# A change to a kernel

A Trainium2 kernel in Tile for eight cores. Each change is traced through the code before it is run; then its result is given, and at the end why.

## The inputs

From the reference program:

~~~python
D_MODEL = 1024
BATCH = 1
SEQ = 1024
DEPTH = 1
N_META = 16
BLOCK = 128
WINDOW = 128
N_PAD = BLOCK - N_META
ROPE_THETA = 10000.0
SWA_HEADS = 8
SWA_KV_HEADS = 2
SWA_HEAD_DIM = 64
MLA_HEADS = 4
MLA_Q_RANK = 256
MLA_KV_RANK = 256
MLA_NOPE_DIM = 128
MLA_ROPE_DIM = 64
MLA_V_DIM = 128
SWA_Q_COLS = SWA_HEADS * SWA_HEAD_DIM
SWA_KV_COLS = SWA_KV_HEADS * SWA_HEAD_DIM
MLA_OUT_COLS = MLA_HEADS * MLA_V_DIM
D_MIX = SWA_Q_COLS + MLA_OUT_COLS
IN_SPLITS = (SWA_Q_COLS, SWA_Q_COLS + SWA_KV_COLS, SWA_Q_COLS + 2 * SWA_KV_COLS,
             SWA_Q_COLS + 2 * SWA_KV_COLS + MLA_Q_RANK,
             SWA_Q_COLS + 2 * SWA_KV_COLS + MLA_Q_RANK + MLA_KV_RANK)
IN_COLS = SWA_Q_COLS + 2 * SWA_KV_COLS + MLA_Q_RANK + MLA_KV_RANK + MLA_ROPE_DIM
N_GROUPS = 4
EXPERTS_PER_GROUP = 8
N_EXPERTS = N_GROUPS * EXPERTS_PER_GROUP
TOP_K = 2
D_EXPERT = 256
LN_EPS = 1e-5
RMS_EPS = 1e-6
ALPHA = (2.0 * DEPTH) ** 0.25
BETA = (8.0 * DEPTH) ** -0.25
NEG = -1e30
~~~

The reference program's inputs, by name, type and shape, before any split over the cores:

~~~text
x: bfloat16 [1, 1024, 1024]
meta_tokens: bfloat16 [16, 1024]
ln_in_g: bfloat16 [1024]
ln_in_b: bfloat16 [1024]
w_in: bfloat16 [1, 1024, 1344]
swa_sinks: bfloat16 [1, 8]
mla_q_norm_g: bfloat16 [1, 256]
mla_w_uq: bfloat16 [1, 256, 768]
mla_kv_norm_g: bfloat16 [1, 256]
mla_w_ukv: bfloat16 [1, 256, 1024]
swa_out_norm_g: bfloat16 [1, 512]
mla_out_norm_g: bfloat16 [1, 512]
w_o: bfloat16 [1, 1024, 1024]
ln1_g: bfloat16 [1, 1024]
ln1_b: bfloat16 [1, 1024]
moe_w_group: bfloat16 [1, 1024, 4]
moe_b_group: bfloat16 [1, 4]
moe_w_router: bfloat16 [1, 1024, 32]
moe_b_router: bfloat16 [1, 32]
moe_w_gate: bfloat16 [1, 32, 1024, 256]
moe_w_up: bfloat16 [1, 32, 1024, 256]
moe_w_down: bfloat16 [1, 32, 256, 1024]
ln2_g: bfloat16 [1, 1024]
ln2_b: bfloat16 [1, 1024]
~~~

## The kernel

This version passes the check below. Parts that the changes do not touch are left out, as marked.

~~~python
import math
import numpy as np
import ml_dtypes
from contextlib import ExitStack
from concourse import mybir
import concourse.bass as bass
from concourse.libnrt import CoreAddress, get_dma_mask_from_physical
from concourse.replica_groups import logical_to_physical_core_id
BF = mybir.dt.bfloat16
F32 = mybir.dt.float32
U32 = mybir.dt.uint32
OP = mybir.AluOpType
AF = mybir.ActivationFunctionType
AX = mybir.AxisListType
G = [list(range(8))]
C8 = ("core_a", "core_b", "hbm")
ALPHA = 2.0 ** 0.25
AH = 1.1875
LN_EPS = 1e-5
RMS_EPS = 1e-6
NEG = -1e30
CAP = 128
NROW = 8 * CAP
NK = NROW // 128
NT = 5
ACT_ONEHOT = (3,)
def input_shard_spec():
    return {
        "x": (None, C8, None),
        "moe_w_gate": (None, C8, None, None),
        "moe_w_up": (None, C8, None, None),
        "moe_w_down": (None, C8, None, None),
    }
def _tables():
    inv = 10000.0 ** (-np.arange(0, 64, 2, dtype=np.float32) / 64)
    i = np.arange(128)
    sc = np.float32(192 ** -0.5)
    def cs(pos):
        a = pos.astype(np.float32)[:, None] * inv[None, :]
        return np.cos(a).astype(np.float32), np.sin(a).astype(np.float32)
    cm, sm = cs(np.arange(16))
# ... lines 42 to 45 left out
    for r in range(8):
# ... lines 47 to 61 left out
        if r == 0:
            j = np.arange(128)
            prev = (j[None, :] < 16) & (j[None, :] + 112 > i[:, None])
        else:
            prev = i[None, :] > i[:, None]
        own = i[None, :] <= i[:, None]
# ... lines 68 to 88 left out
def send_to(arm, home, src=None):
    node = arm.node_id_4 if arm is not None else 0
    to = logical_to_physical_core_id(home, node)
    me = int(arm) % 128 if arm is not None else logical_to_physical_core_id(src, node)
    return CoreAddress.from_physical(to), get_dma_mask_from_physical(me, to)
def kernel(tc, ins, outs):
    nc = tc.nc
    V, S, P, T, SY = nc.vector, nc.scalar, nc.gpsimd, nc.tensor, nc.sync
# ... lines 97 to 102 left out
    with es:
        p1 = es.enter_context(tc.tile_pool(name="p1", bufs=1))
        p3 = es.enter_context(tc.tile_pool(name="p3", bufs=2))
        p2 = es.enter_context(tc.tile_pool(name="p2", bufs=2))
        psb = es.enter_context(tc.tile_pool(name="psb", bufs=2, space=bass.MemoryType.PSUM))
        pss = es.enter_context(tc.tile_pool(name="pss", bufs=4, space=bass.MemoryType.PSUM))
        dp = es.enter_context(tc.tile_pool(name="dp", bufs=1, space=bass.MemoryType.DRAM))
# ... lines 110 to 113 left out
        def t(shape, dt, name):
            if name in shared:
                return p1.tile(shape, dt, name=name, tag=shared[name])
            if name in ("h1p", "t1", "h2p", "t2", "lnx_xh", "hres2", "xr"):
                return p3.tile(shape, dt, name=name, tag="w4")
            return p1.tile(shape, dt, name=name)
        def big():
            return psb.tile([128, 1024], F32, tag="big", name="big")
        def sm():
            return pss.tile([128, 512], F32, tag="sm", name="sm")
        def smb():
            return pss.tile([128, 1024], BF, tag="sm", name="smb")
        ET = mybir.EngineType
        with tc.manual_schedule(engines={ET.PE, ET.DVE, ET.Activation, ET.Pool, ET.SP}):
# ... lines 128 to 141 left out
            def row(n):
                return ins[n][:] if len(ins[n].shape) == 1 else ins[n][0]
            def vec_load(dst, rows, base, eng):
                o = 0
                for n, k in rows:
                    eng.dma_start(dst[o:o + k, :], row(n).rearrange("(k p) -> k p", p=128))
                    voff[n] = base + o
                    o += k
# ... lines 150 to 172 left out
            def rows_bc(dst, n):
                SY.dma_start(dst, row(n).unsqueeze(0).to_broadcast([128, dst.shape[1]]))
# ... lines 175 to 214 left out
            def vec_T(src, n, b):
                vps = smb()
                T.transpose(vps[:, 0:n], src[:], ident[0:n, 0:n])
                V.tensor_copy(vT[:, b:b + n], vps[:, 0:n])
            def vcol(n, k):
                return vT[:, voff[n] + k:voff[n] + k + 1]
            def rsqrt(out, in_ap, mul, eps, n):
                tmp = p2.tile([128, 1], F32, tag="rs_tmp", name="rs_tmp")
                k = 0 if eps == LN_EPS else 1
                S.activation(tmp[0:n], in_ap, AF.Sqrt, bias=epst[0:n, k:k + 1], scale=mul)
                V.reciprocal(out, tmp[0:n])
            def ln_stats(src, n, nm, st=None):
                if st is None:
                    st = t([128, 2, 6], F32, nm + "_st")
                    for k in range(2):
                        V.bn_stats(st[0:n, k], src[0:n, k * 512:(k + 1) * 512])
                mv = t([128, 2], F32, nm + "_mv")
                V.bn_aggr(mv[0:n], st[0:n])
                r = t([128, 1], F32, nm + "_r")
                rsqrt(r[0:n], mv[0:n, 1:2], 1.0, LN_EPS, n)
                return mv, r
            hT = t([128, 2, 8, 144], BF, "hT")
            XC, MC = slice(0, 128), slice(128, 144)
            def ln_scale(src, n, nm, mv, r):
                xh = t([n, 1024], F32, nm + "_xh")
                for i in range(2):
                    V.tensor_scalar(xh[:, i * 512:(i + 1) * 512], src[:, i * 512:(i + 1) * 512], mv[0:n, 0:1], r[0:n],
                                    OP.subtract, OP.mult)
                return xh
            def nat(ps, cols, n, lo, w, split=2, part=None, ks=(0, 8)):
                last = split * 8 - 1
                for i in range(split * 8):
                    if (part is None or i // 8 == part) and ks[0] <= i % 8 < ks[1]:
                        T.matmul(ps[0:n, 0:w], hT[:, i // 8, i % 8, cols], w_in[:, i % 8, lo:lo + w], start=(i == 0), stop=(i == last))
                return ps
            def rope_nat(src, n, H, c_, s_, tag):
                ta = p2.tile([128, H, 2, 32], F32, tag="wa", name=tag + "a")
                tb = p2.tile([128, H, 2, 32], F32, tag="wb", name=tag + "b")
                sv = src.rearrange("p (h t c) -> p h t c", t=2, c=32)
                cb_ = c_.unsqueeze(1).unsqueeze(1).to_broadcast([n, H, 2, 32])
                sb_ = s_.unsqueeze(1).to_broadcast([n, H, 32])
                V.tensor_tensor(ta[0:n], sv, cb_, OP.mult)
                V.scalar_tensor_tensor(tb[0:n, :, 0], sv[:, :, 1], -1.0, sb_, OP.mult, OP.mult)
                V.tensor_tensor(tb[0:n, :, 1], sv[:, :, 0], sb_, OP.mult)
                return ta, tb
            PP = t([128, 4 * 1152 + 4 * 9 * 128], BF, "PP")
# ... lines 261 to 264 left out
            def ssq_of(ps, n, w, tag):
                junk = p2.tile([128, 512], BF, tag="sg", name="junk")
                ssq = t([128, 1], F32, tag + "_ssq")
                S.activation(junk[0:n, 0:w], ps, AF.Square, accum_out=ssq[0:n])
                rr = t([128, 1], F32, tag + "_rr")
                rsqrt(rr[0:n], ssq[0:n], 1.0 / w, RMS_EPS, n)
                return rr
            def ssq_part(ps, w, tag):
                junk = p2.tile([128, 512], BF, tag="sg", name="junk")
                ssq = t([128, 2], F32, tag + "_ss2")
                S.activation(junk[:, 0:w], ps, AF.Square, accum_out=ssq[:, 0:1])
                S.activation(ssq[:, 1:2], ssq[:, 0:1], AF.Sqrt, bias=epst[:, 1:2], scale=1.0 / w)
                return ssq[:, 1:2]
# ... lines 278 to 285 left out
            def fill(n, w=512):
                for _ in range(n):
                    T.matmul(fd[:, 0:w], zt[:, 0:128], zt[:, 0:w], start=True, stop=True, skip_group_check=True)
# ... lines 289 to 310 left out
            GRP = [(V, 0, 4), (V, 4, 5), (S, 5, 8)]
            NV = 5
# ... lines 313 to 322 left out
            def h_part(dst):
                for (eng, a, b), ps in zip(GRP, lnT):
                    for k in range(a, b):
                        src = ps[:, (k - a) * 128:(k - a + 1) * 128]
                        if eng is V:
                            V.tensor_scalar(dst[:, k], src, vcol("ln_in_g", k), vcol("ln_in_b", k), OP.mult, OP.add)
                        else:
                            S.activation(dst[:, k], src, AF.Identity, bias=vcol("ln_in_b", k), scale=vcol("ln_in_g", k))
            h_part(hT[:, 0, :, XC])
# ... lines 332 to 367 left out
            def ka_rope(dst, c):
                V.tensor_tensor(ka1[:, c], kar[:, c], cosT[:, c], OP.mult)
                V.tensor_tensor(ka2[:, c], pr[:, c], sinT[:, c], OP.mult)
                V.tensor_tensor(dst, ka1[:, c], ka2[:, c], OP.add)
# ... lines 372 to 383 left out
            cqn = p2.tile([128, 256], F32, tag="sg", name="cqn")
# ... lines 385 to 408 left out
            SC = 192 ** -0.5
# ... lines 410 to 413 left out
            def q_nope(a):
                qn = sm()
                for h in range(2):
                    for i in range(4):
                        T.matmul(qn[:, h * 128:(h + 1) * 128], w_uq[:, i % 2, (2 * a + h) * 192:(2 * a + h) * 192 + 128], cqT[:, i // 2, i % 2],
                                 start=(i == 0), stop=(i == 3))
                qns.append(qn[:, 0:256].rearrange("p (h q) -> p h q", h=2))
                S.copy(qnT[:, 0, 2 * a:2 * a + 2], qns[a])
            def q_nope_lo(a):
                hh = slice(2 * a, 2 * a + 2)
                V.tensor_tensor(qnT[:, 1, hh], qns[a], qnT[:, 0, hh], OP.subtract)
# ... lines 425 to 448 left out
            def q_lat(k):
                for h in range(4):
                    for i in range(2):
                        T.matmul(qls[k][:, h * 128:(h + 1) * 128], wukT[:, h, k], qnT[:, i, h], start=(i == 0), stop=(i == 1))
# ... lines 453 to 462 left out
            def swa_q_mm(k0, k1):
                for k in range(k0, k1):
                    T.matmul(qps, hT[:, 0, k, XC], w_in[:, k, 0:512], start=(k == 0), stop=(k == 7))
# ... lines 466 to 470 left out
            def meta_rows():
                rmk_j = p2.tile([128, 512], BF, tag="sg", name="junk")
                S.activation(rmk_j[0:16, 0:256], mkv[0:16, 0:256], AF.Square, accum_out=rmk[0:16, 0:1])
                P.tensor_scalar(rmk[0:16, 1:2], rmk[0:16, 0:1], 1.0 / 256, RMS_EPS, OP.mult, OP.add)
                P.tensor_tensor(rmk[0:16, 0:1], rmk[0:16, 1:2], mhalf[0:16], OP.pow)
                ta, tb = rope_nat(mkv[0:16, 320:384], 16, 1, cosM, sinM, "kr")
                V.tensor_tensor(krm[0:16, 0:64], ta[0:16].rearrange("p h t c -> p h (t c)"), tb[0:16].rearrange("p h t c -> p h (t c)"), OP.add)
                S.activation(meta_kv[0:16], mkv[0:16, 0:256], AF.Copy, scale=rmk[0:16, 0:1])
                S.copy(every[0:16, 0, 768:896], mkv[0:16, 384:512])
                ka_rope(every[:, 0, 640:656], MC)
                S.activation(act0[:], epst[:, 0:1], AF.Exp)
# ... lines 482 to 488 left out
            def meta_T():
                tpm = smb()
                for c, src in enumerate((meta_kv[:, 0:128], meta_kv[:, 128:256], krm)):
                    T.transpose(tpm[:, c * 128:(c + 1) * 128], src, ident)
                V.tensor_copy(meta_kvT[:], tpm[:, 0:384].rearrange("p (c q) -> p c q", q=128)[:, :, 0:16])
            def meta_scores():
                mps = sm()
                mpss.append(mps)
                for h in range(4):
                    o_ = mps[:, h * 16:(h + 1) * 16]
                    T.matmul(o_, qlT[:, 0, h], meta_kvT[:, 0], start=True, stop=False)
                    T.matmul(o_, qlT[:, 1, h], meta_kvT[:, 1], start=False, stop=False)
                    T.matmul(o_, qrT[:, h], meta_kvT[:, 2], start=False, stop=True)
            def meta_max():
                mps = mpss[0]
                V.tensor_copy(msc[:].rearrange("p h k -> p (h k)"), mps[:, 0:64])
                V.tensor_reduce(mmax[:], msc[:], axis=AX.X, op=OP.max)
# ... lines 506 to 509 left out
            def swa_q_rope():
                ta, tb = rope_nat(qps, 128, 8, cosA, sinA, "qa")
                qab.append((ta, tb))
            def swa_qas():
                ta, tb = qab[0]
                V.tensor_tensor(qas[:].rearrange("p m a c -> p a m c"), ta[:].rearrange("p (a m) t c -> p a m (t c)", a=2),
                                tb[:].rearrange("p (a m) t c -> p a m (t c)", a=2), OP.add)
            def swa_prev():
                V.tensor_copy(pkv, every[:, bass.ds(vpid, 1), 640:896].rearrange("p o c -> p (o c)"))
            def swa_qT():
                tp = smb()
                for m in range(4):
                    T.transpose(tp[:, m * 128:(m + 1) * 128], qas[:, m].rearrange("p a c -> p (a c)"), ident)
                V.tensor_copy(qaz[0:64, 0].rearrange("p m q -> p (m q)"), tp[0:64, 0:512])
                S.copy(qaz[64:128, 1].rearrange("p m q -> p (m q)"), tp[64:128, 0:512])
# ... lines 525 to 529 left out
            HS = [slice(0, 4), slice(4, 8)]
            def swa_scores(gq):
                sps = big()
                sv = sps[:].rearrange("p (h k) -> p h k", k=256)
                for i in range(2):
                    T.matmul(sv[:, 2 * i:2 * i + 2], ident, smask[:, 0:256].unsqueeze(1).to_broadcast([128, 2, 256]), start=True, stop=False,
                             skip_group_check=True)
                for m in range(4):
                    T.matmul(sv[:, m].rearrange("p (b k) -> p b k", b=2), qaz[:, gq, m], own_prev, start=False, stop=True,
                             skip_group_check=True)
                return sv
            def swa_max(gq, sv):
                hs = HS[gq]
                V.tensor_reduce(smax[:, hs], sv, axis=AX.X, op=OP.max)
                V.tensor_tensor(smax[:, hs], smax[:, hs], sinkb[:, hs], OP.max)
                V.tensor_scalar(nsm[:, hs], smax[:, hs], -1.0, None, OP.mult)
            def swa_exp(gq, sv):
                for m in range(4):
                    h = 4 * gq + m
                    S.activation(Psw[:, h], sv[:, m], AF.Exp, bias=nsm[:, h:h + 1], accum_out=ssum[:, h:h + 1])
            def swa_pT(gq, copy=V.tensor_copy):
                tp = smb()
                for m in range(4):
                    h = 4 * gq + m
                    for b in range(2):
                        j = m * 2 + b
                        T.transpose(tp[:, j * 128:(j + 1) * 128], Psw[:, h, b * 128:(b + 1) * 128], ident)
                copy(PswT[:, HS[gq]].rearrange("p h b q -> p (h b q)"), tp[:])
            def swa_pv(gq):
                for m in range(4):
                    h = 4 * gq + m
                    T.matmul(oa[gq][:, m * 64:(m + 1) * 64], PswT[:, h, 0], va_own[:, 64 * gq:64 * gq + 64], start=True, stop=False)
                    T.matmul(oa[gq][:, m * 64:(m + 1) * 64], PswT[:, h, 1], pkv[:, 128 + 64 * gq:192 + 64 * gq], start=False, stop=True)
# ... lines 563 to 567 left out
            def m_scores(h, mid=None):
                sp = big()
                for w, c in ((qlT[:, 0, h], 256), (qrT[:, h], 512), (qlT[:, 1, h], 384)):
                    for n in range(2):
                        T.matmul(sp[:, n * 512:(n + 1) * 512], w, ev[:, 4 * n:4 * n + 4, c:c + 128], start=(c == 256), stop=False,
                                 skip_group_check=True)
                if mid:
                    mid()
                T.matmul(sp[:, bass.ds(ppid * 128, 128)], ident, smask[:, 0:128], start=False, stop=True, skip_group_check=True)
                return sp
            def m_reduce(h, sp):
                V.tensor_reduce(mx[:, h:h + 1], sp[:], axis=AX.X, op=OP.max)
            def m_max(h, sp):
                m_reduce(h, sp)
                m_exp(h, sp)
            def m_exp(h, sp):
                V.tensor_scalar(nmx[:, h:h + 1], mx[:, h:h + 1], mmax[:, h:h + 1], -1.0, OP.max, OP.mult)
                S.activation(Pm[:, h, 0:1024], sp[:], AF.Exp, bias=nmx[:, h:h + 1], accum_out=msum[:, h, 0:1])
                S.activation(Pm[:, h, 1024:1040], msc[:, h], AF.Exp, bias=nmx[:, h:h + 1], accum_out=msum[:, h, 1:2])
            def m_pT(h, copy=V.tensor_copy):
                tp = smb()
                for j in range(8):
                    T.transpose(tp[:, j * 128:(j + 1) * 128], Pm[:, h, j * 128:(j + 1) * 128], ident)
                tpm_ = smb()
                T.transpose(tpm_[:, 0:128], Pm[:, h, 1024:1152], ident)
                copy(PmT[:, h, 0:8].rearrange("p j q -> p (j q)"), tp[:])
                copy(PmT[:, h, 8], tpm_[:, 0:128])
            def m_pv(h):
                olp = sm()
                for c in range(2):
                    o_ = olp[:, c * 128:(c + 1) * 128]
                    for j in range(8):
                        T.matmul(o_, ev[:, j, c * 128:(c + 1) * 128], PmT[:, h, j], start=(j == 0), stop=False)
                    T.matmul(o_, meta_kv[:, c * 128:(c + 1) * 128], PmT[:, h, 8], start=False, stop=True)
                return olp
# ... lines 603 to 607 left out
            def ob_out(h, olp):
                V.tensor_copy(olT[:, h].rearrange("p c q -> p (c q)"), olp[:, 0:256])
                V.tensor_tensor(ms1[:, h:h + 1], msum[:, h, 0:1], msum[:, h, 1:2], OP.add)
                V.reciprocal(mrec[:, h:h + 1], ms1[:, h:h + 1])
            def ob_mm(h):
                obp = sm()
                for c in range(2):
                    T.matmul(obp[:, 0:128], olT[:, h, c], w_uv[:, c, h], start=(c == 0), stop=(c == 1))
                return obp
            def ob_norm(h, obp, eng=V):
                if eng is V:
                    V.tensor_scalar(obb[:, h], obp[:, 0:128], mrec[:, h:h + 1], None, OP.mult)
                else:
                    S.activation(obb[:, h], obp[:, 0:128], AF.Copy, scale=mrec[:, h:h + 1])
            def ob_sq(h):
                junk = p2.tile([128, 512], BF, tag="sg", name="junk")
                S.activation(junk[:, 0:128], obb[:, h], AF.Square, accum_out=ssb[:, h:h + 1])
            def ob_T(h, eng=V):
                tp = smb()
                T.transpose(tp[:, 0:128], obb[:, h], ident)
                if eng is V:
                    V.tensor_scalar(obT[:, h], tp[:, 0:128], vT[:, 24 + h:25 + h], None, OP.mult)
                else:
                    S.activation(obT[:, h], tp[:, 0:128], AF.Copy, scale=vT[:, 24 + h:25 + h])
            def o_mm(ps, oT, k, k0, start, stop):
                for n in range(2):
                    T.matmul(ps[n], oT[:, k], w_o[:, k0 + k, H2[n]], start=start, stop=stop)
# ... lines 635 to 643 left out
            hall = dp.tile([1024, 1024], BF, name="hall")
# ... lines 645 to 653 left out
            def w_load(e, parts=(0, 1, 2)):
                for i in parts:
                    d, n = ((wg, "gate"), (wu, "up"), (wd, "down"))[i]
                    SY.dma_start(d[:, e], ins["moe_w_" + n][0, e].rearrange("(k p) c -> p k c", p=128))
# ... lines 658 to 661 left out
            ypack = dp.tile([NROW, 1024], BF, name="ypack")
            ypack2 = dp.tile([NROW, 1024], BF, name="ypack2")
            ydr = dp.tile([NROW, 1024], BF, name="ydr")
            def clear(dst):
                SY.dma_start(dst[:].rearrange("(z p) f -> p z f", p=128), zt[:].unsqueeze(1).to_broadcast([128, NK, 1024]))
# ... lines 667 to 687 left out
            m_max(1, sp1)
            m_pT(0, S.copy)
            swa_q_rope()
            swa_qas()
            sp2 = m_scores(2)
            m_pT(1, S.copy)
            m_max(2, sp2)
            swa_prev()
            swa_qT()
            for c in range(2):
                V.tensor_scalar(w_uv[:, c], w_ukv[:, c].rearrange("p (h c) -> p h c", c=256)[:, :, 128:256],
                                vT[:, gkv + c:gkv + c + 1], None, OP.mult)
            olp = m_pv(0)
            ob_out(0, olp)
            sp3 = m_scores(3)
            m_pT(2, S.copy)
            m_max(3, sp3)
            olp = m_pv(1)
            ob_out(1, olp)
            sw0 = swa_scores(0)
            swa_max(0, sw0)
            m_pT(3, S.copy)
            swa_exp(0, sw0)
            sw1 = swa_scores(1)
            swa_max(1, sw1)
            sk = t([128, 8], F32, "sk")
            V.tensor_tensor(sk[:], sinkb, smax[:], OP.subtract)
            swa_exp(1, sw1)
            S.activation(sk[:], sk[:], AF.Exp)
            S.activation(act0[:], epst[:, 0:1], AF.Sqrt)
            obp0, obp1 = ob_mm(0), ob_mm(1)
            ob_norm(0, obp0)
            ob_norm(1, obp1)
            olp = m_pv(2)
            ob_out(2, olp)
            ob_T(0)
            ob_T(1)
            olp = m_pv(3)
            swa_pT(0)
            ob_out(3, olp)
            mpb_ = big()
            mpb = [mpb_[:, H2[n]] for n in range(2)]
            o_mm(mpb, obT, 0, 4, True, False)
            obp2 = ob_mm(2)
            ob_norm(2, obp2, S)
            swa_pT(1)
            ob_sq(0)
            ob_sq(1)
            ob_sq(2)
            oaT = t([128, 4, 128], BF, "oa_oT")
            oab = t([128, 8, 64], BF, "oab")
            oaf = oab[:].rearrange("p h c -> p (h c)")
            srec = t([128, 8], F32, "srec")
            oa = [sm()[:, 0:256], sm()[:, 0:256]]
            def oa_norm(gq):
                hs = HS[gq]
                V.tensor_tensor(oab[:, hs], oa[gq].rearrange("p (h c) -> p h c", c=64),
                                srec[:, hs].unsqueeze(2).to_broadcast([128, 4, 64]), OP.mult)
            def oa_T(gq):
                tp = smb()
                for k in range(2):
                    T.transpose(tp[:, k * 128:(k + 1) * 128], oaf[:, (2 * gq + k) * 128:(2 * gq + k + 1) * 128], ident)
                V.tensor_scalar(oaT[:, 2 * gq], tp[:, 0:128], vT[:, 20 + 2 * gq:21 + 2 * gq], None, OP.mult)
                S.activation(oaT[:, 2 * gq + 1], tp[:, 128:256], AF.Copy, scale=vT[:, 21 + 2 * gq:22 + 2 * gq])
            swa_pv(0)
            V.tensor_tensor(ssum[:], ssum[:], sk[:], OP.add)
            V.reciprocal(srec[:], ssum[:])
            oa_norm(0)
            o_mm(mpb, obT, 1, 4, False, False)
            obp3 = ob_mm(3)
            ob_norm(3, obp3, S)
            ob_T(2, S)
            ob_sq(3)
            swa_pv(1)
            oa_norm(1)
            o_mm(mpb, obT, 2, 4, False, False)
            ob_T(3)
            oa_T(0)
            rra = ssq_of(oaf, 128, 512, "oa")
            sb3 = t([128, 1], F32, "sb3")
            V.tensor_reduce(sb3[:], ssb[:], axis=AX.X, op=OP.add)
            rrb = t([128, 1], F32, "rrb")
            rsqrt(rrb[:], sb3[:], 1.0 / 512, RMS_EPS, 128)
            o_mm(mpb, obT, 3, 4, False, True)
            oa_T(1)
            mpa_ = big()
            mpa = [mpa_[:, H2[n]] for n in range(2)]
            o_mm(mpa, oaT, 0, 0, True, False)
            o_mm(mpa, oaT, 1, 0, False, False)
            hres2 = t([128, 1024], F32, "hres2")
            for n in range(2):
                V.scalar_tensor_tensor(hres2[:, H2[n]], mpb[n], rrb[:], hA[:, H2[n]], OP.mult, OP.add)
            for n in range(2):
                for k in (2, 3):
                    T.matmul(mpa[n], oaT[:, k], w_o[:, k, H2[n]], start=False, stop=(k == 3))
            t1 = t([128, 1024], F32, "t1")
            fd1 = big()
            for _ in range(4):
                T.matmul(fd1[:, 0:512], zt[:, 0:128], zt[:, 0:512], start=True, stop=True, skip_group_check=True)
            h1p = t([128, 1024], F32, "h1p")
            hs1 = t([128, 8], F32, "hs1")
            hq2 = p2.tile([128, 512], BF, tag="sg", name="hq2")
            for i in range(2):
                V.scalar_tensor_tensor(h1p[:, H2[i]], mpa[i], rra[:], hres2[:, H2[i]], OP.mult, OP.add, accum_out=hs1[:, i:i + 1])
                S.activation(hq2[:], h1p[:, H2[i]], AF.Square, accum_out=hs1[:, 2 + i:3 + i])
            m1 = hs1[:, 4:5]
            V.tensor_scalar(m1, hs1[:, 0:1], hs1[:, 1:2], 1.0 / 1024, OP.add, OP.mult)
            nm1 = hs1[:, 7:8]
            V.tensor_scalar(nm1, m1, -1.0, None, OP.mult)
            S.activation(t1[:, H2[1]], h1p[:, H2[1]], AF.Identity, bias=nm1)
            P.tensor_tensor(t1[:, H2[1]], t1[:, H2[1]], g1[:, H2[1]], OP.mult)
            V.tensor_tensor(hs1[:, 5:6], m1, nm1, OP.mult)
            V.scalar_tensor_tensor(t1[:, 0:256], h1p[:, 0:256], m1, g1[:, 0:256], OP.subtract, OP.mult)
            V.tensor_scalar(hs1[:, 6:7], hs1[:, 2:3], hs1[:, 3:4], 1.0 / 1024, OP.add, OP.mult)
            V.tensor_scalar(hs1[:, 6:7], hs1[:, 6:7], hs1[:, 5:6], 0.0, OP.add, OP.max)
            S.activation(hs1[:, 6:7], hs1[:, 6:7], AF.Sqrt, bias=epst[:, 0:1])
            V.scalar_tensor_tensor(t1[:, 256:512], h1p[:, 256:512], m1, g1[:, 256:512], OP.subtract, OP.mult)
            r1 = t([128, 1], F32, "ln1_r")
            V.reciprocal(r1[:], hs1[:, 6:7])
            for _ in range(5):
                T.matmul(fd1[:, 0:512], zt[:, 0:128], hq2[:], start=True, stop=True, skip_group_check=True)
            xn1 = t([128, 1024], BF, "xn1")
            for i in range(2):
                V.scalar_tensor_tensor(xn1[:, H2[i]], t1[:, H2[i]], r1[:], b1[:, H2[i]], OP.mult, OP.add)
            def transposed(dst, src, act_only=False):
                for i in range(2):
                    tp = smb()
                    for k in range(4):
                        kk = 4 * i + k
                        T.transpose(tp[:, k * 128:(k + 1) * 128], src[:, kk * 128:(kk + 1) * 128], ident)
                    d = dst[:, 4 * i:4 * i + 4].rearrange("p k q -> p (k q)")
                    if i and not act_only:
                        V.tensor_copy(d, tp[:, 0:512])
                    else:
                        S.copy(d, tp[:, 0:512])
            rt = t([128, 2], F32, "rt")
            cc.remote_dma_broadcast_einops(hall[0:512], xn1[0:64], remote_sem=cc.sems[0], repeat="R p f -> S (R p) f")
            h1T = t([128, 8, 128], BF, "h1T")
            transposed(h1T, xn1)
            lps = sm()
            T.matmul(lps[:, 0:40], ones[0:1], rb16[:], start=True, stop=False, skip_group_check=True)
            lg, le = lps[:, 0:8], lps[:, 8:40]
            for k in range(8):
                T.matmul(lps[:, 0:40], h1T[:, k], w_r[:, k], start=False, stop=(k == 7), skip_group_check=True)
            fd2 = big()
            def warm5(n):
                for _ in range(n):
                    T.matmul(fd2[:, 0:512], zt[:, 0:128], zt[:, 0:512], start=True, stop=True, skip_group_check=True)
            warm5(5)
            gm8 = t([128, 8], F32, "gm8")
            V.max(gm8[:], lg)
            gi8 = t([128, 8], U32, "gi8")
            V.max_index(gi8[:], gm8[:], lg)
            ing = t([128, 32], F32, "ing")
            pen = t([128, 4], F32, "pen")
            V.tensor_tensor(pen[:], iota128[:, 0:4], gi8[:, 0:1].to_broadcast([128, 4]), OP.not_equal)
            V.scalar_tensor_tensor(ing[:].rearrange("p (g e) -> p g e", e=8), pen[:].unsqueeze(2).to_broadcast([128, 4, 8]), -3e38,
                                   le.rearrange("p (g e) -> p g e", e=8), OP.mult, OP.add)
            em8 = t([128, 8], F32, "em8")
            V.max(em8[:], ing[:])
            ei8 = t([128, 8], U32, "ei8")
            V.max_index(ei8[:], em8[:], ing[:])
            cc.remote_dma_broadcast_einops(route[:], ei8[:, 0:2], remote_sem=cc.sems[1], repeat="R p f -> S p R f")
            cc.remote_dma_broadcast_einops(hall[512:1024], xn1[64:128], remote_sem=cc.sems[2], repeat="R p f -> S (R p) f")
            cc.wait_inc(cc.sems[1], 16, acquire=[route[:]])
            cc.wait_inc(cc.sems[0], 16, acquire=[hall[0:512]])
            cc.wait_inc(cc.sems[2], 16, acquire=[hall[512:1024]])
            ccx.__exit__(None, None, None)
            ngm = t([128, 1], F32, "ngm")
            V.tensor_scalar(ngm[:], gm8[:, 0:1], -1.0, None, OP.mult)
            gex = t([128, 4], F32, "gex")
            gsum = t([128, 1], F32, "gsum")
            S.activation(gex[:], lg[:, 0:4], AF.Exp, bias=ngm[:], accum_out=gsum[:])
            wk = t([128, 2], F32, "wk")
            d12 = t([128, 1], F32, "d12")
            V.tensor_tensor(d12[:], em8[:, 1:2], em8[:, 0:1], OP.subtract)
            S.activation(d12[:], d12[:], AF.Exp)
            den = t([128, 1], F32, "den")
            V.tensor_scalar(den[:], d12[:], 1.0, gsum[:], OP.add, OP.mult)
            V.reciprocal(wk[:, 0:1], den[:])
            V.tensor_tensor(wk[:, 1:2], wk[:, 0:1], d12[:], OP.mult)
            sd = t([128, 1], F32, "sd")
            S.activation(sd[:], den[:], AF.Silu)
            warm5(4)
            M = t([128, 8, 4], BF, "Mx")
            Mk = t([128, 2, 8, 4], F32, "Mk")
            V.tensor_tensor(Mk[:], route[:].rearrange("p r k -> p k r").unsqueeze(3).to_broadcast([128, 2, 8, 4]),
                            eloc.unsqueeze(1).unsqueeze(1).to_broadcast([128, 2, 8, 4]), OP.is_equal)
            V.tensor_tensor(M[:], Mk[:, 0], Mk[:, 1], OP.add)
            pps = sm()
            pv = pps[:, 0:32].rearrange("p (r e) -> p r e", e=4)
            T.matmul(pv, upper, M[:], start=True, stop=False, skip_group_check=True)
            for s in range(1, 8):
                T.matmul(pv[:, s:8], ones, M[:, 0:8 - s], start=False, stop=(s == 7), skip_group_check=True)
            qps_ = sm()
            qv = qps_[:, 0:32].rearrange("p (r e) -> p r e", e=4)
            T.matmul(qv, upper, M[:], start=True, stop=False, skip_group_check=True)
            for s in range(1, 4):
                T.matmul(qv[:, :, s:4], ones, M[:, :, 0:4 - s], start=False, stop=(s == 3), skip_group_check=True)
            posm = t([128, 8, 4], F32, "posm")
            V.scalar_tensor_tensor(posm[:], pv, 1.0, M[:], OP.add, OP.mult)
            V.tensor_copy(rkb[:, :, 0:4, 2], qv)
            posx = t([128, 8], F32, "posx")
            XO = t([128, NT * 2048], BF, "XO")
            Oh = XO[:, 0:NT * 1024].rearrange("p (e r q) -> p e r q", e=NT, r=8)
            xg = XO[:, NT * 1024:].rearrange("p (e f) -> p e f", e=NT)
            idxg = t([128, NT], U32, "idxg")
            idxs = t([128, NT], U32, "idxs")
            idx4 = t([128, 1], U32, "idx4")
            idxs2 = t([128, NT], U32, "idxs2")
            li = t([128, NT, 5], F32, "li")
            def onehot(e):
                pos = posm[:, :, e] if e < 4 else posx[:]
                if e in ACT_ONEHOT:
                    for r in range(8):
                        S.activation(Oh[:, e, r], iota1b, AF.Abs, bias=pos[:, r:r + 1], scale=-1.0)
                    S.activation(Oh[:, e], Oh[:, e], AF.Relu, bias=1.0, scale=-1.0)
                else:
                    for hr in (slice(0, 4), slice(4, 8)):
                        V.tensor_tensor(Oh[:, e, hr], iota1b.unsqueeze(1).to_broadcast([128, 4, 128]),
                                        pos[:, hr].unsqueeze(2).to_broadcast([128, 4, 128]), OP.is_equal)
            def warm(n):
                for _ in range(n):
                    T.matmul(fd2[:, 0:128], ident, ident, start=True, stop=True, skip_group_check=True)
            def lists(e, lp):
                for r in range(8):
                    T.matmul(lp[:, e * 5:e * 5 + 5], Oh[:, e, r], rkb[:, r, e], start=(r == 0), stop=(r == 7))
            def gather(e, lp):
                with nc.allow_low_precision("row numbers"):
                    V.tensor_reduce(idxg[:, e:e + 1], lp[:, e * 5:e * 5 + 2], axis=AX.X, op=OP.add)
                P.indirect_dma_start(out=xg[:, e], out_offset=None, in_=hall[:],
                                     in_offset=bass.IndirectOffsetOnAxis(ap=idxg[:, e:e + 1], axis=0))
            def slot_rows(es_, lp):
                ee = slice(es_[0], es_[-1] + 1, es_[1] - es_[0] if len(es_) > 1 else 1)
                V.tensor_copy(li[:, ee], lp[:, 0:25].rearrange("p (e c) -> p e c", c=5)[:, ee])
            def slot_ends(ee=slice(0, NT), second=False):
                rw = p2.tile([128, 3, NT], F32, tag="rw", name="rw")
                V.scalar_tensor_tensor(rw[:, 0, ee], li[:, ee, 4], float(CAP), li[:, ee, 2], OP.mult, OP.add)
                V.tensor_scalar(rw[:, 1, ee], li[:, ee, 3], -8192.0, 8192.0 - (CAP if second else 0), OP.mult, OP.add)
                V.tensor_scalar(rw[:, 2, ee], li[:, ee, 2], CAP - 0.5, 8192.0, OP.is_lt if second else OP.is_gt, OP.mult)
                V.tensor_tensor(rw[:, 0, ee], rw[:, 0, ee], rw[:, 1, ee], OP.add)
                V.tensor_tensor((idxs2 if second else idxs)[:, ee], rw[:, 0, ee], rw[:, 2, ee], OP.add)
            def exp_front(e):
                xT = p2.tile([128, 8, 128], BF, tag="wa", name="xT")
                transposed(xT, xg[:, e], act_only=False)
                return xT
            def exp_gu_mm(e, xT, mid=None):
                gu = big()
                gp, up = gu[:, 0:256], gu[:, 256:512]
                for w, ps in ((wg[:, e] if e < 4 else wxg, gp), (wu[:, e] if e < 4 else wxu, up)):
                    if ps is up and mid:
                        mid()
                    for f in range(2):
                        for k in range(8):
                            T.matmul(ps[:, f * 128:(f + 1) * 128], w[:, k, f * 128:(f + 1) * 128], xT[:, k],
                                     start=(k == 0), stop=(k == 7))
                return gp, up
            def exp_act(gu):
                gp, up = gu
                sg = p2.tile([128, 256], F32, tag="sg", name="sg")
                S.activation(sg[:], gp[:, 0:256], AF.Silu)
                hid = p2.tile([128, 2, 128], BF, tag="hid", name="hid")
                V.tensor_tensor(hid[:].rearrange("p f q -> p (f q)"), up[:, 0:256], sg[:], OP.mult)
                return hid
            scatters = []
            def scatter(dst, idx, ysb, cols=(slice(0, 1024),)):
                return [P.indirect_dma_start(out=dst[:], out_offset=bass.IndirectOffsetOnAxis(ap=idx, axis=0), in_=ysb[:, c],
                                             in_offset=None, bounds_check=NROW - 1, oob_is_err=False) for c in cols]
            def exp_down(e, hid, to=(0,), spare=False):
                ed = wd[:, e] if e < 4 else wxd
                ysb = t([128, 1024], BF, "ysbx") if spare else p2.tile([128, 1024], BF, tag="wb", name="ysb") if e < 4 else gin
                yps = [sm(), sm()]
                for n in range(2):
                    for f in range(2):
                        T.matmul(yps[n][:], hid[:, f], ed[:, f, H2[n]], start=(f == 0), stop=(f == 1))
                V.tensor_copy(ysb[:, H2[0]], yps[0][:])
                S.copy(ysb[:, H2[1]], yps[1][:])
                if e == 4 and not spare:
                    return ysb
                send(e, ysb, to)
            def send(e, ysb, to=(0,), idx=None):
                for b in to:
                    for i_ in scatter((ypack, ypack2)[b], (idxs, idxs2)[b][:, e:e + 1] if idx is None else idx, ysb,
                                      ):
                        if to == (0,):
                            for prev in scatters:
                                tc.declare_no_dep(i_.ins, prev.ins, reason="rows of different pairs")
                            scatters.append(i_)
            def extra_ranks():
                V.tensor_tensor(jr4[:], rkb[:, :, 0:4, 2], exoh[:].unsqueeze(1).to_broadcast([128, 8, 4]), OP.mult)
                with nc.allow_low_precision("ranks are small integers"):
                    V.tensor_reduce(rkb[:, :, 4, 2], jr4[:], axis=AX.X, op=OP.add)
            def extra_pos(off):
                V.tensor_tensor(jx[:], posm[:], exoh[:].unsqueeze(1).to_broadcast([128, 8, 4]), OP.mult)
                V.tensor_reduce(posx[:], jx[:], axis=AX.X, op=OP.add)
                V.tensor_scalar(posx[:], posx[:], off, None, OP.add)
            def wx_load(ex):
                exr = V.value_load(ex, min_val=0, max_val=3)
                for dst, src in ((wxg, wg), (wxu, wu), (wxd, wd)):
                    V.tensor_copy(dst, src[:, bass.ds(exr, 1)].rearrange("p o k c -> p (o k) c"))
            Ms = t([128, 4], F32, "Ms")
            Msb = t([128, 4], BF, "Msb")
            cnt = t([128, 4], F32, "cnt")
            jx = t([128, 8, 4], F32, "jx")
            jr4 = t([128, 8, 4], F32, "jr4")
            ov8 = t([128, 8], F32, "ov8")
            exi = t([128, 8], U32, "exi")
            exf = t([128, 1], F32, "exf")
            exoh = t([128, 4], F32, "exoh")
            flags = t([128, 2], U32, "flags")
            wx = t([128, 6144], BF, "wx")
            wxg = wx[:, 0:2048].rearrange("p (k c) -> p k c", k=8)
            wxu = wx[:, 2048:4096].rearrange("p (k c) -> p k c", k=8)
            wxd = wx[:, 4096:6144].rearrange("p (k c) -> p k c", k=2)
            lpA = sm()
            lpB = sm()
            warm5(3)
            onehot(0)
            onehot(3)
            lists(0, lpA)
            warm(12)
            gather(0, lpA)
            onehot(1)
            lists(1, lpB)
            warm(12)
            gather(1, lpB)
            onehot(2)
            lists(2, lpA)
            gather(2, lpA)
            lists(3, lpB)
            warm(2)
            gather(3, lpB)
            P.tensor_copy(wg[0:1, 3, 0, 0:1], xg[0:1, 3, 0:1])
            w_load(3)
            V.tensor_reduce(Ms[:], M[:].rearrange("p r e -> p e r"), axis=AX.X, op=OP.add)
            V.tensor_copy(Msb[:], Ms[:])
            xT = exp_front(0)
            cps = lpB[:, 64:68]
            T.matmul(cps[:, 0:4], ones, Msb[:], start=True, stop=True)
            V.tensor_scalar(ov[:, 0:4], cps[:, 0:4], 128.5, None, OP.is_gt)
            V.max(ov8[:], ov[:])
            V.max_index(exi[:], ov8[:], ov[:])
            V.tensor_copy(cnt[:], cps[:, 0:4])
            V.tensor_copy(exf[:], exi[:, 0:1])
            V.tensor_scalar(exoh[:], iota128[:, 0:4], exf[:], None, OP.is_equal)
            extra_pos(-128.0)
            extra_ranks()
            xTs = []
            gu = exp_gu_mm(0, xT, lambda: xTs.append(exp_front(1)))
            xT = xTs[0]
            onehot(4)
            hid = exp_act(gu)
            def fifth():
                lists(4, lpA)
                gather(4, lpA)
            gu = exp_gu_mm(1, xT, fifth)
            rows_bc(g2, "ln2_g")
            rows_bc(b2, "ln2_b")
            slot_rows((0, 2, 4), lpA)
            slot_rows((1, 3), lpB)
            slot_ends()
            xT = exp_front(2)
            h2_ = exp_act(gu)
            exp_down(0, hid)
            hid = h2_
            V.tensor_copy(rt[:], ei8[:, 0:2])
            e32 = t([128, 2, 32], F32, "e32")
            for k in range(2):
                V.tensor_scalar(e32[:, k], iota128[:, 0:32], rt[:, k:k + 1], None, OP.is_equal)
            Mo = t([128, 8, 4], BF, "Mo")
            V.tensor_tensor(Mo[:].rearrange("p c e -> p (c e)"), e32[:, 0], e32[:, 1], OP.add)
            ru = t([128, 16], U32, "ru")
            V.tensor_copy(ru[:], route[:].rearrange("p r k -> p (r k)"))
            V.tensor_scalar(ru[:], ru[:], 2, None, OP.logical_shift_right)
            rcf = t([128, 8, 2], F32, "rcf")
            V.tensor_copy(rcf[:].rearrange("p r k -> p (r k)"), ru[:])
            oc = t([128, 8, 2, 8], BF, "oc")
            V.tensor_tensor(oc[:], rcf[:].unsqueeze(3).to_broadcast([128, 8, 2, 8]),
                            iota128[:, 0:8].unsqueeze(1).unsqueeze(1).to_broadcast([128, 8, 2, 8]), OP.is_equal)
            gu = exp_gu_mm(2, xT)
            rps = sm()
            rv = rps[:, 0:32].rearrange("p (c e) -> p c e", e=4)
            T.matmul(rv, upper, Mo[:], start=True, stop=False, skip_group_check=True)
            for s in range(1, 4):
                T.matmul(rv[:, :, s:4], ones, Mo[:, :, 0:4 - s], start=False, stop=(s == 3), skip_group_check=True)
            rowv = t([128, 8, 4], F32, "rowv")
            V.scalar_tensor_tensor(rowv[:], iota128[:, 0:8].unsqueeze(2).to_broadcast([128, 8, 4]), float(CAP), rv, OP.mult, OP.add)
            rowx = t([128, 8, 4], F32, "rowx")
            V.tensor_scalar(rowx[:], rv, CAP - 0.5, float(NROW - CAP), OP.is_gt, OP.mult)
            V.tensor_tensor(rowv[:], rowv[:], rowx[:], OP.add)
            rk = t([128, 2], F32, "rk")
            jr = t([128, 2, 32], F32, "jr")
            V.tensor_tensor(jr[:], e32[:], rowv[:].rearrange("p c e -> p (c e)").unsqueeze(1).to_broadcast([128, 2, 32]), OP.mult)
            V.tensor_reduce(rk[:], jr[:], axis=AX.X, op=OP.add)
            xT = exp_front(3)
            h2_ = exp_act(gu)
            exp_down(1, hid)
            hid = h2_
            ocp = sm()
            for k in range(2):
                T.matmul(ocp[:, 0:64].rearrange("p (r c) -> p r c", c=8), ones, oc[:, :, k], start=(k == 0), stop=(k == 1))
            Qn = t([128, NROW], BF, "Qn")
            q0 = t([128, NROW], BF, "q0")
            V.tensor_scalar(q0[:], iotaR, rk[:, 0:1], wk[:, 0:1], OP.is_equal, OP.mult)
            ocm = t([128, 1], F32, "ocm")
            V.tensor_reduce(ocm[:], ocp[:, 0:64], axis=AX.X, op=OP.max)
            wx_load(exi[0:1, 0:1])
            gu = exp_gu_mm(3, xT)
            xT = exp_front(4)
            h2_ = exp_act(gu)
            exp_down(2, hid)
            hid = h2_
            nec = t([128, 4, 7], F32, "nec")
            V.tensor_tensor(nec[:], cnt[:].unsqueeze(2).to_broadcast([128, 4, 7]),
                            tile_thr[:].unsqueeze(1).to_broadcast([128, 4, 7]), OP.is_gt)
            ne = t([128, 4], F32, "ne")
            V.tensor_reduce(ne[:], nec[:], axis=AX.X, op=OP.add)
            nes = t([128, 2], F32, "nes")
            V.tensor_reduce(nes[:, 0:1], ne[:], axis=AX.X, op=OP.add)
            V.tensor_scalar(nes[:, 1:2], ocm[:], CAP + 0.5, 64.0, OP.is_gt, OP.mult)
            V.tensor_copy(flags[:, 0:1], nes[:, 0:1])
            V.tensor_tensor(flags[:, 1:2], nes[:, 0:1], nes[:, 1:2], OP.add)
            V.tensor_scalar(Qn[:], iotaR, rk[:, 1:2], wk[:, 1:2], OP.is_equal, OP.mult)
            gu = exp_gu_mm(4, xT)
            h2_ = exp_act(gu)
            exp_down(3, hid)
            hid = h2_
            idA = t([128, 2, 128], BF, "idA")
            for i, a in enumerate((AH, ALPHA - AH)):
                S.mul(idA[:, i], ident, a)
            QT = t([128, NK, 128], BF, "QT")
            def q_T():
                tp = smb()
                for k in range(NK):
                    T.transpose(tp[:, k * 128:(k + 1) * 128], Qn[:, k * 128:(k + 1) * 128], ident)
                return tp
            fl = nc.values_load(flags[0:1, 1:2], min_val=0, max_val=127)
            ysb4 = exp_down(4, hid)
            V.tensor_copy(idx4[:], idxs[:, 4:5])
            V.tensor_tensor(Qn[:], Qn[:], q0[:], OP.add)
            tq = q_T()
            V.tensor_copy(QT[:].rearrange("p k q -> p (k q)"), tq[:, 0:NROW])
            fd3 = big()
            for _ in range(8):
                T.matmul(fd3[:, 0:512], zt[:, 0:128], zt[:, 0:512], start=True, stop=True, skip_group_check=True)
            with tc.If(fl > 1):
                nx = nc.values_load(flags[0:1, 0:1], min_val=0, max_val=31)
                with tc.If(fl > 63):
                    clear(ypack2)
                    slot_ends(second=True)
                    for e in range(NT):
                        exp_down(e, exp_act(exp_gu_mm(e, exp_front(e))), (1,), True)
                cum = t([128, 4], F32, "cum")
                V.tensor_copy(cum[:], ne[:])
                for e in range(1, 4):
                    V.tensor_tensor(cum[:, e:e + 1], cum[:, e - 1:e], ne[:, e:e + 1], OP.add)
                it = t([128, 1], F32, "it")
                V.memset(it[:], 1.0)
                with tc.For_i(1, nx, 1):
                    m4 = t([128, 4], F32, "m4")
                    V.tensor_scalar(m4[:], cum[:], it[:], None, OP.is_le)
                    V.tensor_reduce(exf[:], m4[:], axis=AX.X, op=OP.add)
                    V.tensor_copy(exi[:, 0:1], exf[:])
                    V.tensor_scalar(exoh[:], iota128[:, 0:4], exf[:], None, OP.is_equal)
                    V.tensor_tensor(m4[:], m4[:], ne[:], OP.mult)
                    off = t([128, 1], F32, "off")
                    V.tensor_reduce(off[:], m4[:], axis=AX.X, op=OP.add)
                    V.tensor_tensor(off[:], off[:], it[:], OP.subtract)
                    V.tensor_scalar(off[:], off[:], 128.0, -128.0, OP.mult, OP.add)
                    V.tensor_scalar(it[:], it[:], 1.0, None, OP.add)
                    extra_pos(off[:])
                    wx_load(exi[0:1, 0:1])
                    lpx = sm()
                    extra_ranks()
                    onehot(4)
                    lists(4, lpx)
                    gather(4, lpx)
                    slot_rows([4], lpx)
                    slot_ends(slice(4, 5))
                    slot_ends(slice(4, 5), True)
                    exp_down(4, exp_act(exp_gu_mm(4, exp_front(4))), (0, 1), True)
                with tc.If(fl > 63):
                    with tc.collective(replica_groups=G, shared_outs=[ydr[:]], sems=1) as cc:
                        cc.remote_dma_broadcast_einops(ydr[:], ypack2[:], remote_sem=cc.sems[0], rearrange="R (S p) f -> S (R p) f")
                        cc.wait_inc(cc.sems[0], 16, acquire=[ydr[:]])
                    yx = XO[:, 0:8192].rearrange("p (k f) -> p k f", k=NK)
                    SY.dma_start(yx, ydr[:].rearrange("(k p) f -> p k f", p=128))
                    rk2 = t([128, 2], F32, "rk2")
                    V.tensor_scalar(rk2[:], rk[:], -float(NROW), None, OP.add)
                    V.tensor_scalar(q0[:], iotaR, rk2[:, 0:1], wk[:, 0:1], OP.is_equal, OP.mult)
                    V.tensor_scalar(Qn[:], iotaR, rk2[:, 1:2], wk[:, 1:2], OP.is_equal, OP.mult)
                    V.tensor_tensor(Qn[:], Qn[:], q0[:], OP.add)
                    QT2 = t([128, NK, 128], BF, "QT2")
                    V.tensor_copy(QT2[:].rearrange("p k q -> p (k q)"), q_T()[:, 0:NROW])
                    for n in range(2):
                        fp = sm()
                        for k in range(NK):
                            T.matmul(fp[:], QT2[:, k], yx[:, k, H2[n]], start=(k == 0), stop=(k == NK - 1))
                        V.scalar_tensor_tensor(xn1[:, H2[n]], fp[:], 1.0 / ALPHA, xn1[:, H2[n]], OP.mult, OP.add)
            st2 = t([128, 4, 6], F32, "st2")
            S.activation(act0[:], epst[:, 0:1], AF.Sqrt)
            yrec = t([128, NK * 1024], BF, "yrec")
            yrec0 = yrec[:, 0:NK * 512].rearrange("p (k f) -> p k f", k=NK)
            yrec1 = yrec[:, NK * 512:].rearrange("p (n k f) -> p n k f", n=2, k=NK)
            yq = [yrec0[:, :, 0:256], yrec0[:, :, 256:512], yrec1[:, 0], yrec1[:, 1]]
            send(4, ysb4, idx=idx4[:])
            with tc.collective(replica_groups=G, shared_outs=[yrec[:]], sems=3) as cc:
                go = t([128, 512], BF, "go")
                P.memset(go[:], 0.0)
                dm = big()
                for _ in range(4):
                    T.matmul(dm[:, 0:512], ident, go[:], start=True, stop=True, skip_group_check=True)
                hq = [sm()[:, 0:256] for n in range(4)]
                for n in range(4):
                    for i in range(2):
                        T.matmul(hq[n], idA[:, i], xn1[:, n * 256:(n + 1) * 256], start=(i == 0), stop=False, skip_group_check=True)
                a2a = ((yrec0, ypack[:, 0:512]), (yrec1[:, 0], ypack[:, 512:768]), (yrec1[:, 1], ypack[:, 768:1024]))
                for n, (dst, src) in enumerate(a2a):
                    cc.remote_dma_broadcast_einops(dst, src, remote_sem=cc.sems[n], rearrange="R (S p) f -> S p R f")
                for n, (dst, src) in enumerate(a2a):
                    cc.wait_inc(cc.sems[n], 16, acquire=[dst])
            for n in range(4):
                for k in range(NK):
# ... lines 1211 to 1238 left out
~~~

## The check

Each version is built for the chip and then run in the instruction-level simulator with its race detector on. The run must end, and the outputs must be finite and agree with the reference within bounds. A version can fail by a data race, a semaphore race, a deadlock, NaN or inf, wrong values, a read of memory that it has not written, or a refusal by the build. The simulator fills memory that was never written with NaN and refuses most reads of bytes that still belong to an earlier tile. Tile gives a tile its slot at its first write; tiles of one tag take their slots in the order in which the code first writes them, while other ready work may be reordered; a deadlock over slots is found when the kernel is built.

## Change 1, to the kernel above

~~~diff
--- before.py
+++ after.py
@@ -885,7 +885,8 @@
             for s in range(1, 4):
                 T.matmul(qv[:, :, s:4], ones, M[:, :, 0:4 - s], start=False, stop=(s == 3), skip_group_check=True)
             posm = t([128, 8, 4], F32, "posm")
-            V.scalar_tensor_tensor(posm[:], pv, 1.0, M[:], OP.add, OP.mult)
+            posb = t([128, 8, 4], BF, "posb")
+            V.scalar_tensor_tensor(posb[:], pv, 1.0, M[:], OP.add, OP.mult)
             V.tensor_copy(rkb[:, :, 0:4, 2], qv)
             posx = t([128, 8], F32, "posx")
             XO = t([128, NT * 2048], BF, "XO")
@@ -897,7 +898,7 @@
             idxs2 = t([128, NT], U32, "idxs2")
             li = t([128, NT, 5], F32, "li")
             def onehot(e):
-                pos = posm[:, :, e] if e < 4 else posx[:]
+                pos = posx[:] if e == 4 else posm[:, :, e] if e in ACT_ONEHOT else posb[:, :, e]
                 if e in ACT_ONEHOT:
                     for r in range(8):
                         S.activation(Oh[:, e, r], iota1b, AF.Abs, bias=pos[:, r:r + 1], scale=-1.0)
@@ -1007,6 +1008,7 @@
             lists(0, lpA)
             warm(12)
             gather(0, lpA)
+            V.scalar_tensor_tensor(posm[:], pv, 1.0, M[:], OP.add, OP.mult)
             onehot(1)
             lists(1, lpB)
             warm(12)
~~~

### Trace

1. Hunks in order.
   - Hunk one adds `posb = t([128, 8, 4], BF, "posb")` (32 elements, 64 bytes per partition, pool p1) and redirects the `scalar_tensor_tensor` over `pv` and `M` from `posm` to `posb`. The `posm` tile() call stays, without a write.
   - Hunk two changes the source in `onehot`: e = 4 takes `posx`, e in `ACT_ONEHOT = (3,)` takes `posm`, and e = 0, 1, 2 take `posb`.
   - Hunk three adds the write of `posm` from `pv` (PSUM tile `pps`, tag "sm") after `gather(0, lpA)` and before `onehot(1)`.

2. Is the write to `posb` legal? Its inputs are `pv` (fp32 in PSUM), the immediate 1.0 and `M` (bf16 in SBUF), so there is only one PSUM tensor input. The output is bf16 in SBUF, so the 4-byte PSUM write rule does not apply. There is no accumulator output and no reduction, so low-precision accumulation does not arise. The operand forms are the old ones except for the output dtype.

3. Does bf16 rounding damage the one-hot comparison? `posm` holds (rank + 1) * M, with M of 0 or 1: whole numbers from 0 to at most 1024. Bf16 holds whole numbers exactly up to 256. `iota1b` is compared over 128 slots, and the slot positions that matter run from 1 to 128. A position of 300 may round to a neighbour near 300, never down to 128. The comparisons for e = 0, 1, 2 keep their result. The e = 4 path, which needs positions beyond 128 after `extra_pos(-128.0)`, still reads the fp32 `posm`, so rounding does not reach it.

4. Does `pv` stay live until the moved read? The "sm" pool has four buffers. The order of first writes is `lps`, `pps`, `qps_`, `lpA` (by `lists(0, lpA)`), `lpB` (by `lists(1, lpB)`), then the `smb()` tiles of `exp_front(0)`. The new read of `pv` comes in the code after `lists(0, lpA)` and before `lists(1, lpB)`. At that point `lps`, `pps`, `qps_` and `lpA` make four. `lpB` can take the slot of `lps`, whose last printed readers, `le` in `ing` and `lg` in `gex`, stand earlier. The longer life of `pps` makes no cycle: its last reader waits only for the matmuls into `pv` and for `M`, both finished earlier in the code.

5. Who reads `posm`, and where is it written first? The printed calls run in this order:
   - `warm5(3)`
   - `onehot(0)`
   - `onehot(3)`
   - `lists(0, lpA)`
   - `warm(12)`
   - `gather(0, lpA)`
   - the new `V.scalar_tensor_tensor(posm[:], ...)`
   - `onehot(1)`

   Trip e = 0: 0 is not in `ACT_ONEHOT`, so `pos = posb[:, :, 0]`, written in hunk one. The two halves 0:4 and 4:8 read written bytes.

   Trip e = 3: `pos = posm[:, :, 3]`. With r = 0 the code issues `S.activation(Oh[:, 3, 0], iota1b, AF.Abs, bias=pos[:, 0:1], scale=-1.0)`. This reads `posm[:, 0, 3]` as a pointer bias. The middle trip r = 4 reads `posm[:, 4, 3]` and the last, r = 7, reads `posm[:, 7, 3]`. All eight stand before the only printed write of `posm`.

6. Could a dependency carry these activations past the later write? The bias reads are traced first, so the later DVE write becomes a write after read: it waits for the activations, not the other way round. The reads have no producer. The tile has no slot yet either, since a slot comes with the first write. Whether p1's left-out `shared` map gives `posm` a common tag is not visible. Either way the bytes were never written under this name: they are unwritten, or another tile's.

7. What would follow if the read went through? With NaN fill, `Oh[:, 3]` would become NaN through Abs and Relu, then reach `lists(3, lpB)` and `idxg`. The read itself comes earlier than any of these.

8. Remaining places. `onehot(1)` and `onehot(2)` read the written `posb`. `extra_pos(-128.0)` reads `posm` long after the write, as does the call inside `For_i`. The added DVE instruction sits between the reduce in `gather(0)` and the compare of `onehot(1)`, and shares no output with either. The growth of 64 bytes before padding is small.

9. Weighing. `pv`'s lifetime, the bf16 positions and the operand rules all close. One fault stands, on every schedule: `onehot(3)` takes its eight bias columns from `posm` before anything writes them. The expected failure is a read of memory never written. A build-time refusal of a tile without a slot is the less likely form of the same fault, and NaN would only come after it.

Verdict before the run: it reads memory that it has not written, or goes out of bounds (chance of passing: 3 in 100).

### Result

The version read memory that it had not written, or went out of bounds.

~~~text
concourse.bass_interp.WorkerFailure: Worker process crashed during simulation: 1 (exit code 1), 2 (exit code 1), 3 (exit code 1), 4 (exit code 1), 5 (exit code 1), 6 (exit code 1), 7 (exit code 1), 8 (exit code 1)
Worker 1 raised RuntimeError: Attempt to read data for sbuf tensor posm_1080 (id: 140) accessed memory that's uninitialized
(The other workers' errors are in this exception's `raised`, and on stderr.)
~~~

## Trying a fix

Step 5 found this fault. The message's sbuf tensor posm_1080 (id 140) is `posm`, whose columns `onehot(3)` reads as bias before its write. Worker 1 raised the RuntimeError; workers 1 to 8 all crashed. The write has to precede `onehot(3)`; it may still follow `onehot(0)`.

~~~diff
--- before.py
+++ after.py
@@ -1005,9 +1005,9 @@
             warm5(3)
             onehot(0)
+            V.scalar_tensor_tensor(posm[:], pv, 1.0, M[:], OP.add, OP.mult)
             onehot(3)
             lists(0, lpA)
             warm(12)
             gather(0, lpA)
-            V.scalar_tensor_tensor(posm[:], pv, 1.0, M[:], OP.add, OP.mult)
             onehot(1)
             lists(1, lpB)
~~~

All eight bias reads of `onehot(3)` now follow a full write of the 32 fp32 columns, and `extra_pos` still finds them. `pv` is read before `lpA` gets its first write, so its life is shorter than in the failing version. The 64 bytes of `posb` already passed allocation. Rounded positions above 256 cannot match a slot up to 128. The remaining risk is a second fault that the crash hid. Chance of passing: 95 in 100.

The patched version passed the check.

The pass confirms that writing `posm` between `onehot(0)` and `onehot(3)` closes the fault on the check's inputs; the patched version was not run on a chip. The patch cures it and keeps `posb`, but the Vector write no longer comes after `gather(0, lpA)`. Just after the `posb` write would also do. The forecast's "cannot match a slot up to 128" rests on left-out lines that fill `iota1b`.

## Why change 1 failed

Outside a loop's body, where Tile itself orders a core's own accesses to a tile by their order in the code, a later write can at most wait for an earlier read; it cannot feed it. The check's statement gives the rule against unwritten reads, and the code gives the order. Before the change, `posm` was written above `def onehot(e)`, ahead of every call. A chip would be harmed too: by program order the bias would be whatever bytes lay there, giving wrong one-hot columns for local expert 3 (not run).

The trace in hindsight. Steps 5 and 6 decided it. The run bore out the form that step 9 expected, not the build-time refusal that it held less likely.

Step 4's order of first writes holds from `lps` on. It leaves out earlier tiles of the tag, such as the two `smb()` tiles of `transposed(h1T, xn1)`, but the four before `lpB` are `lps`, `pps`, `qps_` and `lpA`, as it says. Its claim that the last reader of `pps` "waits only for the matmuls into `pv` and for `M`" is false: that reader is the moved write of `posm`, and by step 6 it also waits for the eight activations of `onehot(3)`. They stand earlier in the code, so there is still no cycle.

Step 6 left open what `shared` does with `posm`; the message reports uninitialized bytes. Step 3's example of 300 is wrong: between 256 and 512 bf16 holds the even whole numbers, so 300 is exact, and it is an odd position such as 301 that rounds. Its conclusion is unchanged. Step 3's range of `iota1b` rested on left-out lines. The patched version keeps `posb`, and its pass supports step 3 for the check's inputs.

To carry over. When a change splits one tile into two and moves the original's write later, list every reader of the original in call order, resolving helper arguments such as `e in ACT_ONEHOT`, and check that the write precedes the first of them.
